# A change to a kernel

A Trainium2 kernel in raw Bass. Each change is traced through the code before it is run; then its result is given, and at the end why.

## The inputs

From the reference program:

~~~python
D_MODEL = 1024
BATCH = 1
SEQ = 256
DEPTH = 2
GRID_W = 64
CTX_LEN = 256
NORM_EPS = 1e-6
RW_HEAD_DIM = 64
RW_DIM = D_MODEL // 2
RW_HEADS = RW_DIM // RW_HEAD_DIM
RW_LORA_W = 32
RW_LORA_A = 32
RW_LORA_G = 96
RW_GN_EPS = 64e-5
RW_COLS = 3 * RW_DIM + 2 * RW_LORA_W + 2 * RW_LORA_A + RW_LORA_G
RW_SPLITS = (RW_DIM, 2 * RW_DIM, 3 * RW_DIM, 3 * RW_DIM + 2 * RW_LORA_W, 3 * RW_DIM + 2 * RW_LORA_W + 2 * RW_LORA_A)
MB_HEAD_DIM = 64
MB_DIM = D_MODEL // 2
MB_HEADS = MB_DIM // MB_HEAD_DIM
MB_GROUPS = 2
MB_STATE = 128
MB_CONV = 5
MB_CHUNK = 128
MB_XBC = MB_DIM + 2 * MB_GROUPS * MB_STATE
MB_COLS = MB_DIM + MB_XBC + 2 * MB_HEADS
MB_SPLITS = (MB_DIM, MB_DIM + MB_XBC)
MIX_IN = RW_COLS + MB_COLS
MIX_OUT = RW_DIM + MB_DIM
NA_HEAD_DIM = 64
NA_HEADS = D_MODEL // NA_HEAD_DIM
NA_KH = 8
NA_KW = 16
NA_QB = 16
NA_KB = 32
D_FF = 2816
N_EXPERTS = 8
TOP_K = 2
CONV_WIDTH = 3
D_CONV = 512
N_DIFF_HEADS = 4
DIFF_QK_DIM = 64
DIFF_V_DIM = 128
N_FOURIER_GROUPS = 8
def setup_inputs(seed=0):
    out = dict(first_inputs(seed))
    for name, value in second_inputs(seed + 1).items():
        if name != "x":
            out[name + "_2"] = value
    return out
def setup_inputs(seed=0):
    import zlib
    import numpy as np
    out = dict(_drawn_inputs(seed))
    spreads = {}
    factors = {'rw_w_up': 5.039,
     'rw_k_k': 2.896,
     'rw_k_a': 2.956,
     'rw_gn_w': 5.097,
     'rw_gn_b': 19.76,
     'mb_conv_b': 4.258,
     'mb_d': 4.603,
     'mb_norm_w': 2.811,
     'na_rpb': 27.257,
     'moe_router_b': 17.977,
     'ctx_2': 3.707,
     'ada_b_2': 5.807,
     'lambda_qk_2': 8.0,
     'subln_g_2': 8.0}
    for name, (base, spread) in spreads.items():
        noise = np.random.default_rng([zlib.crc32(name.encode()), seed]).standard_normal(out[name].shape)
        drawn = base * np.exp(spread * noise) if base else spread * noise
        out[name] = jnp.asarray(drawn.astype(out[name].dtype))
    for name, factor in factors.items():
        out[name] = (out[name] * factor).astype(out[name].dtype)
    return out
~~~

## The kernel

This version passes the check below. Parts that the changes do not touch are left out, as marked.

~~~python
import math
from contextlib import ExitStack
import numpy as np
import concourse.bass as bass
from concourse import mybir
F32 = mybir.dt.float32
ALU = mybir.AluOpType
ACT = mybir.ActivationFunctionType
AX = mybir.AxisListType
P = 128
D = 1024
KT = D // P
TC = 256
TL = 256
T = TC + TL
NCH = T // P
CTX, LAT = slice(0, TC), slice(TC, T)
# ... lines 18 to 20 left out
HD = 64
# ... lines 22 to 25 left out
FF = 2816
FT = FF // P
# ... lines 28 to 33 left out
DECAY = math.exp(-0.5)
CAP, GROUPS_OF = 96, 3
EXTRA = 5
MRING, MCOLS, PART = 14, 1408, 352
DOWN = [(p, c) for p in range(2) for c in range(PART // 32)]
ITEMS = 32 + len(DOWN)
def uses(i):
    return len(range(i % MRING, ITEMS, MRING))
RING = 6
# ... lines 43 to 53 stand in the diff
assert len(GROUP_OF) == ADA * len(LATER) and len(GROUPS) == 1 + FT + KT
CHUNKS, SUMS = 4, 8
COLUMNS = [("b_ada", 96), ("ada_b_2", 96), ("norm_mix", 16), ("norm_ffn", 16), ("norm_final", 8),
           ("c", 8), ("c_ctx", 8), ("c_2", 8), ("c_ctx_2", 8), ("rw_a0", 8), ("rw_k_k", 4),
           ("rw_k_a", 4), ("rw_r_k", 8), ("rw_gn_w", 4), ("rw_gn_b", 4), ("mb_conv_w", 40),
           ("mb_conv_b", 8), ("mb_norm_w", 4), ("mu_prev", 13), ("mu_next", 13), ("ln_g_2", 32),
           ("ln_b_2", 32), ("conv_w_2", 12), ("subln_g_2", 1)]
ROWS = [("mb_dt_bias", 16), ("mb_a_log", 16), ("mb_d", 8), ("moe_router_b", 8), ("lambda_qk_2", 256)]
def offsets(parts):
# ... lines 63 to 83 left out
def constants():
# ... lines 85 to 88 left out
    c["mean"] = np.full((P, P), 1.0 / D)
# ... lines 90 to 92 left out
    c["head"] = i // HD == t // HD
    c["heads"] = i % 32 == 16 * (t // HD)
# ... lines 95 to 105 left out
    n = np.arange(TL)
    ang = 2 * np.pi * ((n[:, None] * n[None, :]) % TL) / TL
    norm = 1 / math.sqrt(TL * P)
    c["dft_c"] = (norm * np.cos(ang)).reshape(2, P, TL).transpose(1, 0, 2).reshape(P, 512)
    c["dft_s"] = (-norm * np.sin(ang)).reshape(2, P, TL).transpose(1, 0, 2).reshape(P, 512)
# ... lines 111 to 129 left out
    return np.ascontiguousarray(
        np.concatenate([np.asarray(c[n], np.float32) for n, _ in CONSTS], 1))
def plan_slots(w):
    slots, first = [], {}
    def add(name, source, k0, kt, cols):
        first[name] = len(slots)
# ... lines 136 to 173 left out
    def did(self, engine, *names):
        self.count[engine] = self.count.get(engine, 0) + 1
        for name in names:
            assert (engine, name) not in self.values, (engine, name)
            self.values[engine, name] = self.count[engine]
        return 1
    def at(self, engine, name):
        return 1 if self.known is None else self.known[engine, name]
# ... lines 182 to 188 left out
def build(nc, w, out, counts, stop="end"):
    did, at, now = counts.did, counts.at, counts.now
    PE, AC, VE, GP = "tensor", "scalar", "vector", "gpsimd"
    PEM, ACM, VEM = "tensor, experts", "scalar, experts", "vector, experts"
    slots, first = plan_slots(w)
    with ExitStack() as ctx:
# ... lines 195 to 199 left out
        def cut(t, start, *dims):
            n = int(np.prod(dims))
            ap = t[:, start:start + n]
            if len(dims) == 2:
                ap = ap.rearrange("p (a b) -> p a b", a=dims[0])
            if len(dims) == 3:
                ap = ap.rearrange("p (a b c) -> p a b c", a=dims[0], b=dims[1])
            if len(dims) == 4:
                ap = ap.rearrange("p (a b c d) -> p a b c d", a=dims[0], b=dims[1], c=dims[2])
            return ap
        consts, cols, rows = sb("consts", NCONST), sb("cols", NCOL), sb("rows", NROW)
        h_t, a_t, mix_t = sb("h", KT * T), sb("a", KT * T), sb("mix", KT * T)
        hT, aT, mix = (cut(t, 0, KT, T) for t in (h_t, a_t, mix_t))
        ring_t = sb("ring", RING * SLOT)
        csil = cut(sb("csil", 32), 0, 2, KT, 2)
        mods = cut(sb("mods", 384), 0, 192, 2)
        gs = cut(sb("gs", 128), 0, 8, KT, 2)
        tmpA, tmpB = sb("tmpA", T), sb("tmpB", T)
        small = sb("small", 800)
        arena = sb("arena", 15872)
        bank = [ctx.enter_context(nc.psum_tensor(f"bank{b}", [P, 512], F32))[:, :] for b in range(8)]
# ... lines 221 to 234 left out
        pe_done, act_done, vec_done = sem("pe_done"), sem("act_done"), sem("vec_done")
        pool_done = sem("pool_done")
# ... lines 237 to 247 left out
        def slot(s):
            kt, width, _ = slots[s]
# ... lines 250 to 294 left out
        of = {"ym": arena, "lora": arena, "w0": arena, "k": arena, "v": arena, "h": h_t, "mix": mix_t}
        of.update({f"ring {i}": ring_t for i in range(1, 6)})
        def take(where, *dims):
# ... lines 298 to 300 left out
            return cut(of[where], start, *dims)
        ex = [take("ym", 2, 258) for _ in range(2)]
# ... lines 303 to 320 left out
        G = cut(arena, 0, FT, T)
        sg = [tmpA, tmpB]
        chunk = [cut(arena, FT * T + 1024 * i, 4, 256) for i in range(CHUNKS)]
        sums = [cut(mix_t, 512 * ((i + 4) % SUMS), 2, 256) for i in range(SUMS)]
        later_rows = arena[:, 15360:15872]
        ROWS_BANK, TURNED_BANK = 6, 7
        q1 = cut(arena, 0, KT, TL)
        k1 = cut(mix_t, 0, KT, T)
        v1 = cut(arena, 2048, NCH, D)
        rb = cut(arena, 6144, 16, 6 * GRID_W)
        prt = [arena[:, 12288 + T * i:12288 + T * i + T] for i in range(7)] + [tmpA]
        pr = [prt[0:2], prt[2:4]]
        pt = [[cut(t, 0, NCH, P) for t in prt[i:i + 2]] for i in (4, 6)]
        negmax, esum, rsum = (cut(small, 32 * i, 16, 2) for i in range(3))
        rspread, o1 = a_t[:, 0:256], cut(a_t, 2048, KT, TL)
# ... lines 336 to 347 left out
        lg, gates, ge, rank, chosen = (cut(small, 16 * i, 2, NE) for i in range(5))
        cmp_, cm2 = cut(small, 80, 2, NE, NE), cut(small, 208, 2, NE, NE)
        mx, sm = small[:, 336:338], small[:, 338:340]
        place = cut(small, 340, 2, NE)
        over, order = small[:, 356:372], small[:, 372:388]
        posb, gateb = cut(small, 388, 2, 14), cut(small, 416, 2, 14)
        which, w_pick, info = cut(small, 444, EXTRA, 16), cut(small, 524, EXTRA, 16), small[:, 604:620]
        place_past = cut(small, 620, 2, 2, NE)
        gb = cut(arena, 0, 4, TL)
        gc = cut(arena, 1024, 4, TL)
        vp = cut(arena, 2048, 4, TL + 2)
        q2, k2 = cut(arena, 3080, 4, TL), cut(arena, 4104, 4, T)
# ... lines 360 to 364 left out
        neg2, sum2, rec2 = (cut(small, 300 + 16 * i, 8, 2) for i in range(3))
        ratio2, ss2, scale2 = (small[:, 348 + 8 * i:356 + 8 * i] for i in range(3))
        rt = cut(arena, 12296, 2, TL)
        pd = cut(arena, 12808, 2, T)
        lamv = small[:, 0:8]
        lprod = cut(small, 16, 4, 64)
        G2 = cut(arena, 0, F2T, TL)
        fab = cut(arena, 0, 2, KT, 256)
        MODULATED = {0: (0, 0, 0), 1: (0, 0, 3), 2: (0, 1, 0), 3: (0, 1, 3), 5: (1, 0, 0),
                     7: (1, 0, 3), 9: (1, 1, 0), 11: (1, 1, 3), 13: (1, 0, 0)}
        GS = {0: 0, 1: 1, 2: 2, 3: 3, 5: 4, 7: 5, 9: 6, 11: 7, 13: 4}
        AFFINE = {6: 0, 8: 8, 10: 16, 12: 24}
        CENTRED = {st: hT if st == 13 else aT for st in (5, 6, 7, 8, 9, 10, 11, 12, 13)}
# ... lines 378 to 383 stand in the diff
        def _(sy):
            ada_src = w["w_ada"][0].rearrange("(k p) n -> p k n", p=P)
            sy.dma_start(cols, w["cols"]).then_inc(cols_in, 16)
            sy.dma_start(hT[:, :, CTX], w["ctxT"].rearrange("(k p) n -> p k n", p=P)).then_inc(h_in, 16)
            sy.dma_start(hT[:, :, LAT], w["xT"].rearrange("(k p) n -> p k n", p=P)).then_inc(h_in, 16)
            sy.dma_start(consts[:, 0:EARLY], w["consts"][:, 0:EARLY]).then_inc(consts_in, 16)
            for k in range(KT):
                sy.dma_start(ada_first[k], ada_src[:, k, 0:ADA_COLS]).then_inc(ada_in[k], 16)
# ... lines 392 to 398 left out
            def load(s):
# ... lines 400 to 402 left out
                else:
                    sy.wait_ge(pe_done, at(PE, ("slot", old)))
                sy.dma_start(slot(s), slots[s][2]).then_inc(w_full[s % RING], 16)
# ... lines 406 to 414 left out
            def tile_of(s):
                if first["ffn"] <= s < first["ffn2"]:
                    return 2 * ((s - first["ffn"]) // 2) + 1
                if s < first["mix_out"]:
                    return -2
                return FT + s - first["ffn2"] if first["ffn2"] <= s < first["qkv"] else -1
            chunks_in = 0
            s = 0
            while s < len(slots):
# ... lines 424 to 444 left out
                if s == first["ffn"]:
                    sy.wait_ge(pe_done, at(PE, ("y", 15)))
                    for sl, name in ((CTX, "ctxT"), (LAT, "xT")):
                        sy.dma_start(hT[:, :, sl], w[name].rearrange("(k p) n -> p k n", p=P)
# ... lines 449 to 458 left out
                if s == first["qkv"] + RING:
                    sy.wait_ge(pe_done, at(PE, ("ffn out", KT - 1)))
                    sy.wait_ge(vec_done, at(VE, ("chunk", 2 * len(GROUP_OF) - 1)))
                    sy.dma_start(rb.rearrange("p h n -> p (h n)"), w["bias"]).then_inc(bias_in, 16)
                if s == first["moe"]:
                    for old in range(s - RING, s):
                        sy.wait_ge(pe_done, at(PE, ("slot", old)))
# ... lines 466 to 506 left out
        def _(pe):
            mm = nc.tensor.matmul
            def full(s):
                pe.wait_ge(w_full[s % RING], filled(s))
                return slot(s)
# ... lines 512 to 518 left out
            def two_in(name, st, acc, last, b):
                pe.wait_ge(pool_done, at(GP, (name, st)))
# ... lines 521 to 545 left out
            def product(name, s0, n_slots, rhs, sl, banks, before, of=None, then=None):
                n = sl.stop - sl.start
                j = 0
                for s in range(s0, s0 + n_slots):
                    ws = full(s)
                    for t in range(2):
                        b = banks[j % len(banks)]
                        if j >= len(banks):
                            before(j - len(banks))
                        for k in range(KT):
                            if j == 0 and of is not None:
                                normed(of, k)
                            i = mm(bank[b][:, 0:n], ws[:, k, t * P:t * P + P], rhs[:, k, sl],
                                   start=(k == 0), stop=(k == KT - 1))
                        marks = [(name, j)] + ([("slot", s)] if t else [])
                        i.then_inc(pe_done, did(PE, *marks))
                        if then is not None and j:
                            then(j - 1)
                        j += 1
                if then is not None:
                    then(j - 1)
# ... lines 567 to 595 left out
            ws = full(first["zg"])
# ... lines 597 to 602 left out
            i.then_inc(pe_done, did(PE, ("zg", 0), ("slot", first["zg"])))
            full(first["zg"] + 1)
            full(first["dt"])
            for c in range(NCH):
# ... lines 607 to 609 left out
                i.then_inc(pe_done, did(PE, ("zg dt", c), *([("slot", first["zg"] + 1), ("slot", first["dt"])]
# ... lines 611 to 619 left out
            def rkv_tile(n, ks=range(KT)):
                s, m = first["rkv"] + n // 2, 96 if RKV[n] == 13 else P
                ws = full(s)
# ... lines 623 to 625 left out
                if k == KT - 1:
                    i.then_inc(pe_done, did(PE, ("rkv", n), *([("slot", s)] if n % 2 else [])))
# ... lines 628 to 663 left out
            for d in range(2):
                for step in range(NCH):
# ... lines 666 to 680 left out
                    pe.wait_ge(vec_done, at(VE, ("shift", u)))
# ... lines 682 to 686 left out
                    if u == 6:
                        pe.wait_ge(vec_done, at(VE, ("mods", 1)))
# ... lines 689 to 714 left out
            pe.wait_ge(vec_done, at(VE, "kk var"))
            ada_turned(2)
            pe.wait_ge(vec_done, at(VE, ("shift", 8)))
# ... lines 718 to 723 left out
            pe.wait_ge(vec_done, at(VE, ("mods", 2)))
            rkv_tile(11)
            def upwards(n):
# ... lines 727 to 734 left out
                for d in range(2):
                    ws, as_ = slice(32 * d, 32 * d + 32), slice(64 + 32 * d, 96 + 32 * d)
# ... lines 737 to 743 left out
            pe.wait_ge(vec_done, at(VE, ("shift", 9)))
# ... lines 745 to 748 left out
            pe.wait_ge(vec_done, at(VE, ("shift", 12)))
# ... lines 750 to 753 left out
            pe.wait_ge(vec_done, at(VE, ("shift", 13)))
# ... lines 755 to 761 left out
            for j in range(4):
                pe.wait_ge(act_done, at(AC, ("vt", j)))
                if j < 2:
                    pe.wait_ge(pool_done, at(GP, ("rk", j)))
# ... lines 766 to 836 left out
            for u, (d, c, pg) in enumerate(UNITS):
# ... lines 838 to 918 left out
                for jj in range(2):
                    for q in range(2):
                        i = mm(bank[5][:, P * jj + HD * q:P * jj + HD * q + HD],
                               bb[u % 2][:, 2 * q + jj, P:2 * P], us[:, jj, HD * q:HD * q + HD],
                               start=False, stop=True, skip_group_check=True)
                i.then_inc(pe_done, did(PE, ("y", u)))
            def mix_part(j, ks):
                sl = first["mix_out"] + j // 2
                ws = full(sl)
                for k in ks:
# ... lines 929 to 931 left out
                    i = mm(bank[MIX_BANKS[j % 5]], ws[:, k, j % 2 * P:j % 2 * P + P], src,
                           start=(k == 4), stop=(k == 3), skip_group_check=True)
                if ks[-1] == 3:
                    i.then_inc(pe_done, did(PE, ("mix out", j), *([("slot", sl)] if j % 2 else [])))
# ... lines 936 to 942 left out
            for j in range(KT):
                if j >= 5:
                    pe.wait_ge(vec_done, at(VE, ("mix res", j - 5)))
                    mix_part(j, (4, 5, 6, 7))
                mix_part(j, (0, 1, 2, 3))
            squares_two(1, slice(0, T))
            def sum_up(g):
                for q in QUADS_OF[g]:
                    of, m = q // 6, q % 6
                    if of and m == 0:
                        pe.wait_ge(act_done, at(AC, ("later rows", of - 1)))
# ... lines 954 to 959 left out
                    i.then_inc(pe_done, did(PE, ("summed", q)))
            def turn_later(g):
                if g in LAYER_AT:
                    of = LAYER_AT.index(g)
                    pe.wait_ge(act_done, at(AC, ("later rows", of)))
                    if of:
                        pe.wait_ge(vec_done, at(VE, ("later", of - 1)))
                    turned(("later", of), lambda m: later_rows[:, m * P:m * P + P], TURNED_BANK)
            for j in range(FT):
                for i_, kind in enumerate(("ffn1", "ffn3")):
                    s = first[kind, j // 2]
                    ws = full(s)
# ... lines 972 to 974 left out
                    for k in range(KT):
                        if j == 0 and i_ == 0:
                            normed(1, k)
                        i = mm(bank[2 * t + i_], ws[:, k, t * P:t * P + P], aT[:, k, :],
                               start=(k == 0), stop=(k == KT - 1))
                    i.then_inc(pe_done, did(PE, (kind, "tile", j), *([("slot", s)] if t else [])))
# ... lines 981 to 984 left out
            pe.wait_ge(vec_done, at(VE, ("gu", FT - 1)))
            for n in range(KT):
                s = first["ffn2"] + n
                ws = full(s)
                if n >= 4:
                    pe.wait_ge(vec_done, at(VE, ("ffn res", n - 4)))
                for k in range(FT):
                    i = mm(bank[2 + n % 4], ws[:, k, :], G[:, k, :], start=(k == 0), stop=(k == FT - 1))
                i.then_inc(pe_done, did(PE, ("ffn out", n), ("slot", s)))
                sum_up(FT + n)
# ... lines 995 to 1009 stand in the diff
                ws = full(s)
                for c in range(NCH):
                    if n >= 2:
                        pe.wait_ge(act_done, at(AC, ("v1", n - 2)))
                    for k in range(KT):
                        i = mm(bank[3 + n % 2][:, 0:256], aT[:, k, c * P:c * P + P], ws[:, k, :],
                               start=(k == 0), stop=(k == KT - 1))
                    i.then_inc(pe_done, did(PE, ("v1", n), *([("slot", s)] if c == 3 else [])))
                    n += 1
            pe.wait_ge(act_done, at(AC, ("v1", 15)))
            pe.wait_ge(act_done, at(AC, ("k1", 7)))
            def scores(u):
                j, qt = NA_UNITS[u]
                for q in range(2):
                    hp = slice(64 * q, 64 * q + 64)
                    if u >= 2:
                        pe.wait_ge(act_done, at(AC, ("exp1", u - 2, q)))
                    i = mm(bank[2 * (u % 2) + q], q1[hp, j, qt * P:qt * P + P], k1[hp, j, :],
# ... lines 1028 to 1035 left out
            def values(u):
# ... lines 1037 to 1041 left out
                for q in range(2):
                    i = mm(bank[7][HD * q:HD * q + HD, o:o + P], rsum[:, u, q:q + 1].broadcast_to([P, HD]), ident,
# ... lines 1044 to 1049 left out
                for m in range(NCH):
                    for q in range(2):
                        hd = 2 * j + q
                        i = mm(bank[6][HD * q:HD * q + HD, o:o + P], v1[:, m, hd * HD:hd * HD + HD],
# ... lines 1054 to 1065 left out
            pe.wait_ge(pool_done, at(GP, ("norm mean", 13)))
# ... lines 1067 to 1073 left out
            product("na out", first["na_out"], 4, o1, slice(0, TL), [4, 5],
                    lambda j: pe.wait_ge(vec_done, at(VE, ("na res", j))), then=beside)
# ... lines 1076 to 1080 left out
            ws = router_w
            for c in range(2):
                for k in range(KT):
                    if c == 0:
                        normed(3, k)
                    i = mm(bank[1][:, 8 * c:8 * c + 8], aT[:, k, TC + c * P:TC + c * P + P],
                           ws[:, k, :], start=(k == 0), stop=(k == KT - 1), skip_group_check=True)
# ... lines 1088 to 1128 left out
            def expert_block(e, mark):
# ... lines 1130 to 1140 left out
                for p in range(2):
                    for k in range(KT):
                        ws = [landed(16 * p + 2 * k + i) for i in range(2)]
# ... lines 1144 to 1161 left out
                for n, (p, c) in enumerate(DOWN):
                    ws = landed(32 + n)
# ... lines 1164 to 1204 left out
            def context_keys(j):
                ws = full(first["kv2"] + j // 2)
# ... lines 1207 to 1212 left out
            def context_values(c):
                for half in range(2):
                    ws = full(first["kv2"] + 2 + half)
# ... lines 1216 to 1235 left out
            for j in range(4):
                s = first["kv2"] + j // 2
                ws = full(s)
# ... lines 1239 to 1245 left out
                i.then_inc(pe_done, did(PE, ("k2", j), *([("slot", s)] if j % 2 else [])))
            for n in range(4):
                half, c = n // 2, 2 + n % 2
                s = first["kv2"] + 2 + half
                ws = full(s)
# ... lines 1251 to 1254 left out
                i.then_inc(pe_done, did(PE, ("v2", n), *([("slot", s)] if c == 3 else [])))
# ... lines 1256 to 1295 left out
            for i in range(2):
                pe.wait_ge(vec_done, at(VE, ("o2 scaled", i)))
# ... lines 1298 to 1306 left out
            def mlp(i, st):
# ... lines 1308 to 1311 left out
                product(("mlp1", i), first["mlp1", i], 16, aT, LAT, [2, 3],
                        lambda j: pe.wait_ge(vec_done, at(VE, ("relu2", i, j))), of=st)
                pe.wait_ge(vec_done, at(VE, ("relu2", i, F2T - 1)))
                for n in range(KT):
                    if n >= 2:
                        pe.wait_ge(vec_done, at(VE, (("mlp", i), n - 2)))
                    for half in range(2):
                        s = first["mlp2", i, n, half]
                        ws = full(s)
# ... lines 1321 to 1323 left out
                        j.then_inc(pe_done, did(PE, ("slot", s), *([(("mlp", i), n)] if half else [])))
# ... lines 1325 to 1359 left out
        def _(ac):
# ... lines 1361 to 1369 left out
            def root(st, sl):
                n = sl.stop - sl.start
                ac.wait_ge(vec_done, at(VE, ("var", st)))
                act(tmpB[:, 0:n], tmpA[:, 0:n], ACT.Sqrt).then_inc(act_done, did(AC, ("sqrt", st)))
# ... lines 1374 to 1377 left out
            def norm(st, sl):
                root(st, sl)
                if st == 0:
                    ac.wait_ge(pe_done, at(PE, ("ada", KT - 1)))
                    ada_rows_out(0)
                    ac.wait_ge(vec_done, at(VE, ("gs", 0)))
                apply(st, sl)
            def apply(st, sl):
                for k in range(KT):
                    ac.wait_ge(vec_done, at(VE, ("norm", st, k)))
                    for s in range(2):
                        if SEQS[s].start < sl.start or SEQS[s].stop > sl.stop:
                            continue
                        dst, bias = aT, 0.0
                        if st in MODULATED:
                            scale, bias = gs[:, GS[st], k, s:s + 1], mod(*MODULATED[st], k, s)
                        elif st in AFFINE:
                            dst = hT
                            scale = col("ln_g_2", AFFINE[st] + k)
                            bias = col("ln_b_2", AFFINE[st] + k)
                        else:
                            dst, scale = hT, col("norm_final", k)
                        src = hT if st == 13 else aT
                        act(dst[:, k, SEQS[s]], src[:, k, SEQS[s]], ACT.Identity, bias=bias,
                            scale=scale).then_inc(act_done, did(AC, ("norm", st, k, s)))
            def copy(name, dst, src, scale=1.0):
                act(dst, src, ACT.Copy, scale=scale).then_inc(act_done, did(AC, name))
# ... lines 1405 to 1431 left out
            act(flat, small[:, 0:64], ACT.Abs).then_inc(act_done, did(AC, "abs"))
            ac.wait_ge(act_done, now(AC))
            act(flat, flat, ACT.Exp, scale=-1.0).then_inc(act_done, did(AC, "exp abs"))
            ac.wait_ge(act_done, now(AC))
            act(flat, flat, ACT.Ln, bias=1.0).then_inc(act_done, did(AC, "ln"))
# ... lines 1437 to 1455 left out
            act(small[:, 256:320], small[:, 192:256], ACT.Exp).then_inc(act_done, did(AC, "ecs"))
            for u in range(8):
# ... lines 1458 to 1462 left out
                if 2 <= u < 6:
                    ac.wait_ge(vec_done, at(VE, ("shift", u)))
# ... lines 1465 to 1470 left out
            ac.wait_ge(vec_done, at(VE, "kk var"))
            act(kk_var, kk_var, ACT.Sqrt).then_inc(act_done, did(AC, "kk root"))
# ... lines 1473 to 1478 left out
            act(small[:, 424:432], small[:, 416:424], ACT.Sqrt).then_inc(act_done, did(AC, "rs_m"))
            def in_context(n):
# ... lines 1481 to 1484 left out
                for d in range(2):
                    ac.wait_ge(act_done, at(AC, ("ic", d, n)))
                    act(kd[d][:, n, :], ic[d][:, n, :], ACT.Identity, bias=less_ka[:, n:n + 1],
                        scale=col("rw_k_a", n)).then_inc(act_done, did(AC, ("kd 0", d, n)))
# ... lines 1489 to 1508 left out
            def decays(u):
                if u >= 2:
                    ac.wait_ge(vec_done, at(VE, ("state 1", u - 2)))
                for jj in range(2):
# ... lines 1513 to 1515 left out
                    act(ei[:, jj, :], bank[jj][:, 0:P], ACT.Exp, scale=-1.0
                        ).then_inc(act_done, did(AC, ("ei", u, jj)))
            def out_of(name, u, b, dst):
                ac.wait_ge(pe_done, at(PE, (name, u)))
                copy((name, u), dst, cut(bank[b], 0, 4, P))
            def power_out(name, u, i):
                for p in range(2):
                    ac.wait_ge(pe_done, at(PE, (name, u, p)))
                    copy((name, u, p), ED[i][:, p, 0:256], bank[POWER_BANK[p]][:, 0:256])
            def bridge_out(u, lv):
                for p in range(2):
                    ac.wait_ge(pe_done, at(PE, ("Z", u, lv, p)))
                    copy(("Z", u, lv, p), zt[:, 2 * p:2 * p + 2, :], cut(bank[POWER_BANK[p]], 0, 2, P))
# ... lines 1529 to 1531 left out
            for u in range(len(UNITS)):
# ... lines 1533 to 1541 left out
                copy(("xs", u), xs, cut(bank[0], 0, 2, P))
# ... lines 1543 to 1545 left out
                copy(("us", u), us, cut(bank[0], 0, 2, P))
                if not last:
                    power_out("E2", u + 1, 1)
            ac.wait_ge(vec_done, at(VE, "yr var"))
            act(small[:, 96:128], small[:, 64:96], ACT.Sqrt).then_inc(act_done, did(AC, "yr root"))
            for j in range(4):
                ac.wait_ge(pe_done, at(PE, ("yr turned", j)))
                act(mix[:, j, :], bank[5 + j % 2], ACT.Identity, scale=col("rw_gn_w", j),
                    bias=col("rw_gn_b", j)).then_inc(act_done, did(AC, ("gn", j)))
            def first_parts(ns):
                for n in ns:
                    ac.wait_ge(chunk_full[2 * n % CHUNKS], 16 * (2 * n // CHUNKS + 1))
                    if n >= SUMS:
                        ac.wait_ge(pe_done, at(PE, ("summed", (n - SUMS) // 4)))
                    for s in range(2):
                        copy(("first part", n, s), sums[n % SUMS][:, s, :], chunk[2 * n % CHUNKS][:, 0, :],
                             csil[:, LATER[n // ADA][0], 0, s:s + 1])
            for k in range(KT):
                ac.wait_ge(vec_done, at(VE, ("mix res", k)))
                square(1, slice(0, T), k)
                if k >= 4:
                    first_parts(EARLY_PAIRS[k - 4])
            norm(1, slice(0, T))
            first_parts(pairs_of(1))
            def later_rows_out(g):
                if g in LAYER_AT:
                    of = LAYER_AT.index(g)
                    if of:
                        ac.wait_ge(pe_done, at(PE, ("later", of - 1)))
                    ac.wait_ge(pe_done, at(PE, ("summed", 6 * of + 5)))
                    copy(("later rows", of), later_rows, bank[ROWS_BANK])
            for j in range(FT):
                ac.wait_ge(pe_done, at(PE, ("ffn1", "tile", j)))
                if j >= 2:
                    ac.wait_ge(vec_done, at(VE, ("gu", j - 2)))
                act(sg[j % 2], bank[2 * (j % 2)], ACT.Silu).then_inc(act_done, did(AC, ("sg", j)))
                later_rows_out(j)
                first_parts(pairs_of(j + 2))
            for k in range(KT):
                later_rows_out(FT + k)
                ac.wait_ge(vec_done, at(VE, ("ffn res", k)))
                square(2, slice(0, T), k)
# ... lines 1588 to 1597 stand in the diff
            for n in range(16):
                ac.wait_ge(pe_done, at(PE, ("v1", n)))
                copy(("v1", n), v1[:, n % 4, 256 * (n // 4):256 * (n // 4) + 256],
                     bank[3 + n % 2][:, 0:256])
            def weights(u):
                for q in range(2):
                    ac.wait_ge(vec_done, at(VE, ("m1", u, q)))
                    act(pr[u % 2][q], bank[2 * (u % 2) + q], ACT.Exp, bias=negmax[:, u, q:q + 1],
                        accum_out=esum[:, u, q:q + 1]).then_inc(act_done, did(AC, ("exp1", u, q)))
            weights(0)
            for u in range(len(NA_UNITS)):
                if u + 1 < len(NA_UNITS):
                    weights(u + 1)
                for q in range(2):
                    ac.wait_ge(pe_done, at(PE, ("pt1", u, q)))
                    copy(("pt1", u, q), pt[u % 2][q], cut(bank[4 + q], 0, NCH, P))
# ... lines 1614 to 1616 left out
            for k in range(KT):
                if k == 5:
                    root(13, CTX)
                ac.wait_ge(vec_done, at(VE, ("na res", k)))
# ... lines 1621 to 1623 left out
            act(small[:, 32:48], small[:, 32:48], ACT.Exp).then_inc(act_done, did(AC, "ge"))
            for n in range(4):
                ac.wait_ge(pe_done, at(PE, ("atok", n)))
                copy(("atok", n), atok[:, n // 2, 512 * (n % 2):512 * (n % 2) + 512], bank[2 + n])
            apply(13, CTX)
# ... lines 1629 to 1632 left out
            act(small[:, 700:701], ident[:, 0:1], ACT.Copy).then_inc(ac_moe, per)
# ... lines 1634 to 1653 left out
            squares_after(4, LAT, "moe res")
# ... lines 1655 to 1657 left out
            for h in range(2):
                ac.wait_ge(pe_done, at(PE, ("k2 ctx", h)))
                copy(("k2 ctx", h), k2[:, 2 * h:2 * h + 2, CTX], cut(bank[6 + h], 0, 2, 256))
            for c in range(2):
                ac.wait_ge(pe_done, at(PE, ("v2 ctx", c)))
                copy(("v2 ctx", c), v2[:, c, :], bank[5 - c])
            for j in range(4):
                ac.wait_ge(pe_done, at(PE, ("k2", j)))
                copy(("k2", j), k2[:, j, LAT], bank[2 + j % 2][:, 0:TL])
            for n in range(4):
                ac.wait_ge(pe_done, at(PE, ("v2", n)))
                copy(("v2", n), v2[:, 2 + n % 2, 256 * (n // 2):256 * (n // 2) + 256],
                     bank[5 - n % 2][:, 0:256])
            ac.wait_ge(vec_done, at(VE, "vp edge 1"))
            for j in range(16):
                ac.wait_ge(pe_done, at(PE, ("in2", j)))
                src = bank[2 + j % 2][:, 0:TL]
                if j < 4:
                    copy(("in2", j), gc[:, j, :], src)
# ... lines 1677 to 1680 left out
                else:
                    copy(("in2", j), gb[:, j - 12, :], src)
            ac.wait_ge(vec_done, at(VE, "lam sums"))
            act(lamv[:, 2:4], lamv[:, 0:2], ACT.Exp).then_inc(act_done, did(AC, "lam"))
            def weights2(w_):
                for cp in range(2):
                    ac.wait_ge(vec_done, at(VE, ("m2", w_, cp)))
                    act(p2[:, w_ % 2, cp, :], bank[2 * (w_ % 2) + cp], ACT.Exp, bias=neg2[:, w_, cp:cp + 1],
# ... lines 1689 to 1694 left out
            for w_ in range(len(DIFF_UNITS)):
# ... lines 1696 to 1698 left out
                copy(("pt2", w_), pt2[:, w_ % 2, :, :], cut(bank[4 + w_ % 2], 0, NCH, P))
# ... lines 1700 to 1705 left out
            copy("o_attn 0", mix[:, 4:8, TC:TC + P], cut(bank[0], 0, 4, P), col("subln_g_2", 0))
# ... lines 1707 to 1714 left out
            for n in range(8):
                ac.wait_ge(pe_done, at(PE, ("fab", n)))
                copy(("fab", n), fab[:, n // 4, 2 * (n % 4):2 * (n % 4) + 2, :],
                     bank[2 + n % 2].rearrange("p (a b) -> p a b", a=2))
            for g in range(KT):
                ac.wait_ge(pe_done, at(PE, ("fm", g)))
                copy(("fm", g), mix[:, g, LAT], bank[4 + g % 2][:, 0:TL])
# ... lines 1722 to 1728 left out
        def _(gp):
            G = nc.gpsimd
            for j, spare in ((0, 1), (1, 3)):
                gp.wait_ge(vec_done, at(VE, ("kd", 1, j)))
                G.tensor_scalar(kdka[:, j, :], kd[0][:, j, :], col("rw_r_k", j), None, ALU.mult
                                ).then_inc(pool_done, did(GP, ("rk 0", j)))
                G.tensor_scalar(kdka[:, spare, :], kd[1][:, j, :], col("rw_r_k", 4 + j), None, ALU.mult
                                ).then_inc(pool_done, did(GP, ("rk 1", j)))
                gp.wait_ge(pool_done, at(GP, ("rk 1", j)))
                G.tensor_tensor(kdka[:, j, :], kdka[:, j, :], kdka[:, spare, :], ALU.add
                                ).then_inc(pool_done, did(GP, ("rk 2", j)))
                gp.wait_ge(pool_done, at(GP, ("rk 2", j)))
                G.tensor_tensor(kdka[:, j, :], kdka[:, j, :], r_[:, j, :], ALU.mult
                                ).then_inc(pool_done, did(GP, ("rk", j)))
            gp.wait_ge(pe_done, at(PE, ("rk", 3)))
            G.memset(state, 0.0).then_inc(pool_done, did(GP, "state 0"))
            def sum_of(name, st, dst, tile, arrived, n=KT - 1):
                for k in range(1, n):
                    if k == 1:
                        arrived(0)
                    else:
                        gp.wait_ge(pool_done, at(GP, (name, st, k - 1)))
                    arrived(k)
                    G.tensor_tensor(dst, dst if k > 1 else tile(0), tile(k), ALU.add
                                    ).then_inc(pool_done, did(GP, (name, st) if k == n - 1 else (name, st, k)))
            def sum_of_squares(st, sl):
                sum_of("norm sum", st, SQUARES[st][:, 0, sl], lambda k: SQUARES[st][:, k, sl],
                       lambda k: gp.wait_ge(act_done, at(AC, ("square", st, k))))
            def sum_of_residuals(st):
                sum_of("norm mean", st, partial, lambda k: hT[:, k, LAT],
# ... lines 1759 to 1764 stand in the diff
            for st in (6, 8, 10, 12):
                sum_of_residuals(st)
        @block.vector
        def _(ve):
            V = nc.vector
            def wide(ap, *shape):
                return ap.broadcast_to([P, *shape])
            def centre(st, sl):
                n = sl.stop - sl.start
                ve.wait_ge(pe_done, at(PE, ("norm mean", st)))
                for k in range(KT):
                    V.tensor_tensor(CENTRED[st][:, k, sl], hT[:, k, sl], bank[2 if st == 13 else 1][:, 0:n],
                                    ALU.subtract).then_inc(vec_done, did(VE, ("centre", st, k)))
            def variance(st, sl):
                n = sl.stop - sl.start
                ve.wait_ge(pe_done, at(PE, ("norm sum", st)))
# ... lines 1781 to 1791 stand in the diff
                    V.tensor_tensor(dst[:, k, sl], src[:, k, sl], tmpA[:, 0:n], ALU.mult
                                    ).then_inc(vec_done, did(VE, ("norm", st, k)))
            def norm(st, sl):
                if st in CENTRED:
                    centre(st, sl)
                variance(st, sl)
                scaled(st, sl)
            def op(name, ins):
                ins.then_inc(vec_done, did(VE, name))
                ve.wait_ge(vec_done, now(VE))
            def residual(name, j, src, gate, seqs):
                for s in seqs:
                    part = src[:, SEQS[s]] if len(seqs) == 2 else src
                    V.scalar_tensor_tensor(hT[:, j, SEQS[s]], part, mod(*gate, j, s), hT[:, j, SEQS[s]],
# ... lines 1806 to 1811 left out
            def ada_out(r):
                ve.wait_ge(pe_done, at(PE, ("ada turned", r)))
                V.tensor_tensor(mods[:, 16 * r:16 * r + 16, :].rearrange("p (t q) c -> p q t c", q=4),
                                cut(bank[6], 0, 4, 4, 2),
                                wide(col("b_ada", 16 * r, 16).rearrange("p (t q) -> p q t", q=4)[:, :, :, None],
                                     4, 4, 2), ALU.add).then_inc(vec_done, did(VE, ("mods", r)))
            def scales(stages):
                ve.wait_ge(vec_done, now(VE))
                for st in stages:
                    b, layer, piece = MODULATED[st]
                    at0 = 96 * b + 48 * layer + 8 * (piece + 1)
                    g = GS[st]
                    if b:
                        V.tensor_scalar(gs[:, g, :, :], mods[:, at0:at0 + 8, :], 1.0, None, ALU.add
                                        ).then_inc(vec_done, did(VE, ("gs", g)))
                    else:
                        w_ = col("norm_ffn" if piece else "norm_mix", 8 * layer, 8)
                        V.scalar_tensor_tensor(gs[:, g, :, :], mods[:, at0:at0 + 8, :], 1.0,
                                               wide(w_[:, :, None], 8, 2), ALU.add, ALU.mult
                                               ).then_inc(vec_done, did(VE, ("gs", g)))
# ... lines 1832 to 1847 left out
            def columns_out(g):
                if g not in LAYER_AT:
                    return
                of = LAYER_AT.index(g)
                b, layer = LATER[of]
                ve.wait_ge(pe_done, at(PE, ("later", of)))
                for c in range(4):
                    s_, half = c // 2, c % 2
                    src = cut(bank[TURNED_BANK], c * P, 4, 32)[:, :, 0:6].rearrange("p t m -> p m t")
                    base = 96 * b + 48 * layer
                    dst = mods[:, base + half:base + 48:2, s_].rearrange("p (m t) -> p m t", t=4)
                    add = cols[:, COL[("b_ada", "ada_b_2")[b]] + 48 * layer + half:
                               COL[("b_ada", "ada_b_2")[b]] + 48 * layer + 48:2]
                    V.tensor_tensor(dst, src, add.rearrange("p (m t) -> p m t", t=4), ALU.add
                                    ).then_inc(vec_done, did(VE, ("later", of) if c == 3 else ("later part", of, c)))
                scales(([2, 3], [5, 7], [9, 11])[of])
            ve.wait_ge(cols_in, 16)
            norm(0, slice(0, T))
# ... lines 1866 to 1873 left out
            def shift(n):
# ... lines 1875 to 1885 left out
                op(("shift", n), V.scalar_tensor_tensor(dst[:, :, 0:TC - 1], z[:, :, 1:TC], next_,
                                                        dst[:, :, 0:TC - 1], ALU.mult, ALU.add))
# ... lines 1888 to 1928 left out
            for d in range(2):
# ... lines 1930 to 1933 left out
                if d == 0:
                    ve.wait_ge(pe_done, at(PE, "cs"))
                    V.tensor_copy(small[:, 192:256], bank[6][:, 0:64]).then_inc(vec_done, did(VE, "cs"))
# ... lines 1937 to 1980 left out
                        op(("st", u), V.tensor_tensor(cut(st_m, 0, 8, HD), cut(st_m, 0, 8, HD),
                                                      wide(etot[:, :, None], 8, HD), ALU.mult))
# ... lines 1983 to 1988 left out
            ve.wait_ge(act_done, at(AC, "kk root"))
# ... lines 1990 to 2043 left out
            ve.wait_ge(pool_done, at(GP, ("rk 2", 1)))
# ... lines 2045 to 2049 left out
            def decayed(u, part):
# ... lines 2051 to 2065 left out
                if part == 4:
                    if u == 0:
                        ve.wait_ge(pool_done, at(GP, "state 0"))
# ... lines 2069 to 2193 left out
            yh = yt.rearrange("p c (h n) -> p (c h) n", n=HD)
            sq = cut(arena, 11328, 32, HD)
            m_, v_h, rt_ = small[:, 32:64], small[:, 64:96], small[:, 96:128]
            op("yr sum", V.tensor_reduce(m_, yh, AX.X, ALU.add))
            op("yr mean", V.tensor_scalar(m_, m_, 1.0 / HD, None, ALU.mult))
            op("yr centre", V.tensor_tensor(yh, yh, wide(m_[:, :, None], 32, HD), ALU.subtract))
            op("yr sq", V.tensor_tensor(sq, yh, yh, ALU.mult))
            op("yr ss", V.tensor_reduce(v_h, sq, AX.X, ALU.add))
            op("yr var", V.tensor_scalar(v_h, v_h, 1.0 / HD, GN_EPS, ALU.mult, ALU.add))
            ve.wait_ge(act_done, at(AC, "yr root"))
            op("yr rstd", V.reciprocal(m_, rt_))
            op("yr norm", V.tensor_tensor(yh, yh, wide(m_[:, :, None], 32, HD), ALU.mult))
# ... lines 2206 to 2211 left out
            for j in range(KT):
                ve.wait_ge(pe_done, at(PE, ("mix out", j)))
                residual("mix res", j, bank[MIX_BANKS[j % 5]], (0, 0, 2), (0, 1))
                if j >= 4:
                    products_by_partition(EARLY_PAIRS[j - 4])
            norm(1, slice(0, T))
            products_by_partition(pairs_of(1))
            for j in range(FT):
                ve.wait_ge(act_done, at(AC, ("sg", j)))
                ve.wait_ge(pe_done, at(PE, ("ffn3", "tile", j)))
                V.tensor_tensor(G[:, j, :], sg[j % 2], bank[2 * (j % 2) + 1], ALU.mult
                                ).then_inc(vec_done, did(VE, ("gu", j)))
                if j:
                    columns_out(j - 1)
                products_by_partition(pairs_of(j + 2))
            for n in range(KT):
                ve.wait_ge(pe_done, at(PE, ("ffn out", n)))
# ... lines 2229 to 2238 stand in the diff
            op("rb", V.tensor_tensor(flat, flat, wide(const("out_win", 64)[:, None, :], 96, 64), ALU.add))
            def maxima(u):
                j, qt = NA_UNITS[u]
                i0 = (2 - 2 * qt) * GRID_W
                ve.wait_ge(pe_done, at(PE, ("s1", u)))
                for q in range(2):
                    s_lat = bank[2 * (u % 2) + q][:, LAT]
                    V.tensor_tensor(s_lat, s_lat, rb[:, 2 * j + q, i0:i0 + TL], ALU.add
# ... lines 2247 to 2270 left out
            for j in range(KT):
                ve.wait_ge(pe_done, at(PE, ("na out", j)))
                residual("na res", j, bank[4 + j % 2][:, 0:TL], (0, 1, 2), (1,))
                if j == 4:
                    variance(13, CTX)
                if j == 5:
                    scaled(13, CTX)
# ... lines 2278 to 2322 left out
            V.memset(small[:, 701:702], 0.0).then_inc(ve_moe, per)
            for i in range(2):
                op(("order part", i), V.tensor_tensor(cmp_[:, i], cut(const("first", 64), 0, NE, NE),
                                                      wide(over[:, None, NE * i:NE * i + NE], NE, NE), ALU.mult))
# ... lines 2327 to 2331 left out
                op(("which", i), V.scalar_tensor_tensor(which[:, i, :], order, float(i), over,
                                                        ALU.is_equal, ALU.mult))
# ... lines 2334 to 2403 left out
            V.memset(vp[:, :, TL + 1:TL + 2], 0.0).then_inc(vec_done, did(VE, "vp edge 1"))
# ... lines 2405 to 2460 left out
            for i in range(2):
                V.tensor_tensor(o2[:, 4 * i:4 * i + 4, :], cut(bank[6 + i], 0, 4, P),
                                wide(scale2[:, i::2][:, :, None], 4, P), ALU.mult
                                ).then_inc(vec_done, did(VE, ("o2 scaled", i)))
# ... lines 2465 to 2545 left out
~~~

## The check

Each version is built for the chip and then run in the instruction-level simulator with its race detector on. The run must end, and the outputs must be finite and agree with the reference within bounds. A version can fail by a data race, a semaphore race, a deadlock, NaN or inf, wrong values, a read of memory that it has not written, or a refusal by the build. The simulator fills memory that was never written with NaN and refuses most reads of bytes that still belong to an earlier tile.

## Change 1, to the kernel above

~~~diff
--- before.py
+++ after.py
@@ -43,11 +43,11 @@
 SLOT = FT * P
 ADA = 24
 LATER = [(0, 1), (1, 0), (1, 1)]
-GROUPS = [3] + [3 if j % 4 == 3 else 2 for j in range(FT)] + [3, 3, 3, 3, 2, 2, 2, 2]
+GROUPS = [2] + [3 if j % 4 == 3 else 2 for j in range(FT)] + [3, 3, 3, 3, 3, 2, 2, 2]
 GROUP_OF = [g for g, n in enumerate(GROUPS) for _ in range(n)]
 QUADS = len(GROUP_OF) // 4
 QUADS_OF = [[q for q in range(QUADS) if GROUP_OF[4 * q + 3] == g] for g in range(len(GROUPS))]
-EARLY_PAIRS = ((0,), (1,), (2,), ())
+EARLY_PAIRS = ((0,), (1,), (), ())
 def pairs_of(g):
     return [n for n, group in enumerate(GROUP_OF) if group == g]
 LAYER_AT = [GROUP_OF[ADA * (of + 1) - 1] for of in range(len(LATER))]
@@ -378,6 +378,11 @@
         SQUARES = {st: aT if st in (0, 1, 2, 4) else mix for st in range(14)}
         SUM_BANK = {st: {4: 4, 13: 3}.get(st, 0) for st in range(14)}
         partial = tmpB[:, TL:T]
+        raw_q = cut(mix_t, KT * T - KT * (TL + 1), KT, TL + 1)
+        shift_q = small[:, 700:708]
+        Q_BANKS = (1, 2, 3, 4)
+        def raw_query(k):
+            return raw_q[:, (k + 1) % KT, :]
         RESIDUALS = {6: "out2", 8: ("mlp", 0), 10: "fourier", 12: ("mlp", 1)}
         block = ctx.enter_context(nc.Block())
         @block.sync
@@ -995,15 +1000,32 @@
                 turn_later(FT + n - 1)
             sum_up(FT + KT)
             turn_later(FT + KT - 1)
+            def query(j, ks=range(KT)):
+                s = first["qkv"] + j // 2
+                ws = full(s)
+                if j >= len(Q_BANKS):
+                    pe.wait_ge(vec_done, at(VE, ("q1 raw", j - len(Q_BANKS))))
+                for k in ks:
+                    if j == 0 and k == 0:
+                        pe.wait_ge(pool_done, at(GP, ("raw query", KT - 2)))
+                    if j == 0 and k == KT - 1:
+                        pe.wait_ge(vec_done, at(VE, "raw query"))
+                    i = mm(bank[Q_BANKS[j % len(Q_BANKS)]][:, 0:TL + 1], ws[:, k, j % 2 * P:j % 2 * P + P],
+                           raw_query(k), start=(k == 0), stop=(k == KT - 1))
+                if ks[-1] == KT - 1:
+                    i.then_inc(pe_done, did(PE, ("q1", j), *([("slot", s)] if j % 2 else [])))
+            pe.wait_ge(vec_done, at(VE, "query shift"))
+            query(0, range(KT - 1))
             squares_two(2, slice(0, T))
+            query(0, range(KT - 1, KT))
             turn_later(FT + KT)
-            pe.wait_ge(vec_done, at(VE, ("var", 2)))
-            product("q1", first["qkv"], 4, aT, LAT, [1, 2],
-                    lambda j: pe.wait_ge(act_done, at(AC, ("q1", j))), of=2)
-            pe.wait_ge(act_done, at(AC, ("q1", 7)))
+            for j in range(1, KT):
+                query(j)
+            for n in range(4, 6):
+                pe.wait_ge(vec_done, at(VE, ("q1 raw", n)))
             pe.wait_ge(vec_done, at(VE, ("later", 2)))
             product("k1", first["qkv"] + 4, 4, aT, slice(0, T), [1, 2],
-                    lambda j: pe.wait_ge(act_done, at(AC, ("k1", j))))
+                    lambda j: pe.wait_ge(act_done, at(AC, ("k1", j))), of=2)
             n = 0
             for half in range(4):
                 s = first["qkv"] + 8 + half
@@ -1588,10 +1610,21 @@
                 if k + 1 < KT:
                     first_parts(pairs_of(FT + k + 2))
             later_rows_out(FT + KT)
-            norm(2, slice(0, T))
+            root(2, slice(0, T))
+            def query_shift(j):
+                ac.wait_ge(pe_done, at(PE, ("q1", j)))
+                copy(("q1 shift", j), shift_q[:, j:j + 1], bank[Q_BANKS[j % len(Q_BANKS)]][:, TL:TL + 1],
+                     HD ** -0.5)
+            query_shift(0)
+            query_shift(1)
+            apply(2, slice(0, T))
             for j in range(KT):
-                ac.wait_ge(pe_done, at(PE, ("q1", j)))
-                copy(("q1", j), q1[:, j, :], bank[1 + j % 2][:, 0:TL], HD ** -0.5)
+                if j >= 2:
+                    query_shift(j)
+                ac.wait_ge(vec_done, at(VE, ("q1 raw", j)))
+                ac.wait_ge(act_done, at(AC, ("q1 shift", j)))
+                act(q1[:, j, :], q1[:, j, :], ACT.Identity, bias=shift_q[:, j:j + 1], scale=HD ** -0.5
+                    ).then_inc(act_done, did(AC, ("q1", j)))
             for j in range(KT):
                 ac.wait_ge(pe_done, at(PE, ("k1", j)))
                 copy(("k1", j), k1[:, j, :], bank[1 + j % 2])
@@ -1759,6 +1792,12 @@
                        lambda k: gp.wait_ge(vec_done, at(VE, (RESIDUALS[st], k))))
             sum_of_squares(1, slice(0, T))
             sum_of_squares(2, slice(0, T))
+            gp.wait_ge(pe_done, at(PE, ("summed", 16)))
+            gp.wait_ge(vec_done, at(VE, ("gs", GS[2])))
+            for k in range(KT - 1):
+                gp.wait_ge(vec_done, at(VE, ("ffn res", k)))
+                G.tensor_scalar(raw_query(k)[:, 0:TL], hT[:, k, LAT], gs[:, GS[2], k, 1:2], None, ALU.mult
+                                ).then_inc(pool_done, did(GP, ("raw query", k)))
             sum_of("norm mean", 13, tmpB[:, CTX], lambda k: hT[:, k, CTX], lambda k: gp.wait_ge(ctx2_in, 16), KT)
             sum_of_squares(13, CTX)
             sum_of_squares(3, LAT)
@@ -1781,11 +1820,13 @@
                 V.tensor_scalar(tmpA[:, 0:n], bank[SUM_BANK[st]][:, 0:n],
                                 LN_EPS if st in CENTRED else RMS_EPS, None, ALU.add
                                 ).then_inc(vec_done, did(VE, ("var", st)))
-            def scaled(st, sl):
+            def scaled(st, sl, first_=None):
                 n = sl.stop - sl.start
                 ve.wait_ge(act_done, at(AC, ("sqrt", st)))
                 V.reciprocal(tmpA[:, 0:n], tmpB[:, 0:n]).then_inc(vec_done, did(VE, ("rstd", st)))
                 ve.wait_ge(vec_done, now(VE))
+                if first_ is not None:
+                    first_()
                 src = CENTRED[st] if st in CENTRED else hT
                 dst = hT if st == 13 else aT
                 for k in range(KT):
@@ -2229,10 +2270,27 @@
                 residual("ffn res", n, bank[2 + n % 4], (0, 0, 5), (0, 1))
                 if n + 1 < KT:
                     products_by_partition(pairs_of(FT + n + 2))
-                columns_out(FT + n - 1)
+                if n + 1 < KT:
+                    columns_out(FT + n - 1)
+            ve.wait_ge(pe_done, at(PE, ("summed", QUADS - 1)))
+            V.tensor_scalar(raw_query(KT - 1)[:, 0:TL], hT[:, KT - 1, LAT], gs[:, GS[2], KT - 1, 1:2], None, ALU.mult
+                            ).then_inc(vec_done, did(VE, "raw query"))
+            _, layer2, piece2 = MODULATED[2]
+            shift2 = mods[:, 48 * layer2 + 8 * piece2:48 * layer2 + 8 * piece2 + KT, 1]
+            V.tensor_copy(raw_q[:, 0, TL:TL + 1], shift2[:, KT - 1:KT]).then_inc(vec_done, did(VE, "query shift 7"))
+            V.tensor_copy(raw_q[:, 1:KT, TL], shift2[:, 0:KT - 1]).then_inc(vec_done, did(VE, "query shift"))
+            columns_out(FT + KT - 2)
             columns_out(FT + KT - 1)
-            norm(2, slice(0, T))
+            def query(j):
+                ve.wait_ge(pe_done, at(PE, ("q1", j)))
+                ve.wait_ge(act_done, at(AC, ("q1 shift", j)))
+                V.tensor_tensor(q1[:, j, :], bank[Q_BANKS[j % len(Q_BANKS)]][:, 0:TL], tmpA[:, LAT], ALU.mult
+                                ).then_inc(vec_done, did(VE, ("q1 raw", j)))
+            variance(2, slice(0, T))
+            scaled(2, slice(0, T), lambda: [query(j) for j in range(2)])
             columns_out(FT + KT)
+            for j in range(2, KT):
+                query(j)
             ve.wait_ge(bias_in, 16)
             flat = rb.rearrange("p h (r k) -> p (h r) k", k=GRID_W)
             op("rb 0", V.tensor_tensor(flat, flat, wide(const("win", 64)[:, None, :], 96, 64), ALU.mult))
~~~

### Trace

1. Hunks in order.
 - GROUPS and EARLY_PAIRS: modulation pairs move between groups.
 - Definitions: `raw_q` in `mix_t`, `shift_q` in `small`, `Q_BANKS` 1 to 4.
 - PE: the q1 product becomes `query(j)` on 257 columns of un-normalised input. The `var 2` and ACT `q1 7` waits go, and `of=2` moves to k1.
 - ACT: `norm(2)` becomes root, two shifts, apply. q1 is finished in place.
 - GP: seven `raw query` multiplies.
 - VE `scaled`: a callback after rstd.
 - VE main: raw row 7, shift copies, `query(j)`.

2. Group counts. New: 2 + (17·2 + 5·3 = 49) + (5·3 + 3·2 = 21) = 72 = 24·3, with 1+22+8 = 31 groups, so both asserts hold. Group 0 is pairs 0 and 1, which EARLY_PAIRS still issues. Pair 23 falls in g10, 47 in g21 and 71 in g30, so LAYER_AT = [10, 21, 30]; the middle entry was 20. VE reaches `columns_out(21)` at n=0 of the ffn-out loop, and PE reaches `turn_later(FT + n - 1)` = 21 at n=0. ACT reaches `later_rows_out(21)` at j=21, and its quad 11 (pairs 44-47) is in g21. No PE wait before that turn needs a later VE instruction. No cycle appears.

3. Memory of `raw_q`. Start 4096 − 8·257 = 2040, end 4096. `sums[i]` is at 512·((i+4)%8): i=0..3 at 2048-4095, i=7 at 1536-2047. Pairs 64-67 (quad 16) use the former and pair 71 (quad 17) the latter. GP writes k=0..6 into rows 1..7, from 2297 up, after `("summed", 16)`. VE writes row 0 (2040-2296) and every TL column after `("summed", QUADS - 1)`, quad 17. Does GP overlap pair 71? No, its first element is past 2047. `k1` covers all of `mix_t`, but ACT writes k1 only after PE k1, and PE matmuls complete in program order after the queries.

4. Algebra. The old input is h·rstd·gs + shift. The new path gives (Σ h·gs·W)·rstd, then ACT forms q1·s + shift·s with s = HD^-0.5, and `shift_q` already carries s. `shift2` is mods rows 48..55, column 1, matching MODULATED[2] = (0,1,0). Row 0 takes k=7 and rows 1..7 take 0..6, matching `(k + 1) % KT`. `gs` index 2 is written in `columns_out(10)` and GP waits for it. The values are right if the reads are ordered.

5. PSUM. 257 fp32 fit one bank. ffn out used banks 2 to 5; `query(1)` on bank 2 follows the PE wait on VE `query shift`, which comes after every `ffn res`. `query(4)` on bank 1 waits `q1 raw 0`, and VE waited `q1 shift 0` before that, so both readers are finished. k1 on banks 1 and 2 waits raw 4 and 5. v1 on banks 3 and 4 needs raw 6 and 7: k1 j=2 waits ACT `("k1", 0)`, which follows all ACT q1 work. The split group of `query(0)` sits in bank 1 while `squares_two(2)` uses bank 0, so its bits survive.

6. Deadlock around `scaled`. VE after rstd waits PE q1 0 and 1 and ACT shifts 0 and 1. ACT issues those after root and before apply. PE reaches q1 1 after squares, the turn (needs ACT `later rows 2`, issued before root) and query 0. Then VE norms, `columns_out(30)`, query 2; ACT apply, shift 2. PE query 4 needs only raw 0. The last, query 7, needs raw 3. It progresses.

7. Removed waits. `var 2` guarded bank 0; its next writer, a score, comes after ACT v1 15, itself after sqrt 2. ACT `q1 7` is covered for scores by the wait on ACT `("k1", 7)`. The k1 product's `of=2` gates aT. `tmpA[:, LAT]` is stable until later units, and the reciprocal is followed by `ve.wait_ge(vec_done, now(VE))`. `shift_q` at 700-707 is clear of `place_past`, which ends at 652, and ACT waits its own `q1 shift` before the bias read.

8. New hT reads. GP waits `("ffn res", k)` for each k ≤ 6. For k=7 VE reads `hT[:, KT - 1, LAT]` in "raw query". The writer is VE's own `residual("ffn res", 7, ...)`, whose second `scalar_tensor_tensor` writes `hT[:, 7, LAT]`. What lies between? At n=7 products are skipped (`n + 1 < KT` false), `columns_out` is skipped too, and only `ve.wait_ge(pe_done, at(PE, ("summed", QUADS - 1)))` remains.

9. Does that PE wait imply `ffn res 7`? PE's waits on residuals go up to n−4 = 3. Quad 17 needs pairs 68-71; their VE products come from `pairs_of(FT + n + 2)`, last at n=6 (g30), issued before residual 7. ACT's first parts for g30 come at k=6. So summed 17 can be reached with residual 7 still in flight, and it orders nothing about it. The tail of `residual` is left out; its printed part is a bare instruction, not `op(...)`, and its former consumers went through ACT square and PE, needing no own wait.

10. Does VE's queue order suffice? The Trainium skill's VectorE page states that the DRAIN does not make a same-engine read-after-write safe: a following op was measured reading the tail of the previous op's output stale, and a semaphore between the two removes it. The kernel follows this in `op`, in `scales` and after the reciprocal. Here the dependent read directly follows its writer with no `vec_done` wait. The two shift copies read mods written long before, and they are clean.

11. Weighing. Ring slots, banks, algebra and cross-engine waits close. The open place is VE "raw query" reading `hT[:, 7, LAT]` immediately after residual 7 without a wait on `vec_done`. The residual's unseen tail could still hold one. The forecast is a data race reported at that read.

Verdict before the run: it fails with a data race (chance of passing: 28 in 100).

### Result

The version failed with a data race.

~~~text
RaceCondition: Single-core race (core 0)
READ(h) without proper synchronization with prior op WRITE(h) which is DVE instruction #2095, but this READ is only synchronized with DVE instructions through #2093.
Prior Instruction I-21210 : DVE TensorScalarPtr out=[dt.float32@h_set+3840:[[4096, 128], [1, 256]]] in=[dt.float32@bank5_set+256:[[512, 128], [1, 256]], dt.float32@mods_set+95:[[384, 128], [1, 1]], dt.float32@h_set+3840:[[4096, 128], [1, 256]]] op0=AluOpType.mult reverse0=False op1=AluOpType.add reverse1=False apply_transpose=False is_tensor_scalar_addr=False is_scalar_tensor_tensor=True is_tensor_tensor_scan=False negate_second_output=False  update:S[vec_done]++1
Current Instruction I-21212 : DVE TensorScalarPtr wait:S[pe_done]>=737 out=[dt.float32@mix_set+2040:[[4096, 128], [1, 256]]] in=[dt.float32@h_set+3840:[[4096, 128], [1, 256]], dt.float32@gs_set+47:[[128, 128], [1, 1]]] op0=AluOpType.mult reverse0=False op1=AluOpType.bypass reverse1=False apply_transpose=False is_tensor_scalar_addr=False is_scalar_tensor_tensor=False is_tensor_tensor_scan=False negate_second_output=False  update:S[vec_done]++1
~~~

## Trying a fix

Steps 8 to 11 found this fault. I-21210 is `residual("ffn res", 7, ...)` writing `hT[:, 7, LAT]` at h+3840 as DVE #2095; I-21212 is "raw query", reading it with only `pe_done` 737, which covers DVE through #2093. A wait on VE's own count before that read is needed.

~~~diff
--- before.py
+++ after.py
@@ -2274,4 +2274,5 @@
                     columns_out(FT + n - 1)
             ve.wait_ge(pe_done, at(PE, ("summed", QUADS - 1)))
+            ve.wait_ge(vec_done, now(VE))
             V.tensor_scalar(raw_query(KT - 1)[:, 0:TL], hT[:, KT - 1, LAT], gs[:, GS[2], KT - 1, 1:2], None, ALU.mult
                             ).then_inc(vec_done, did(VE, "raw query"))
~~~

At the new line `now(VE)` counts everything VE has issued, including both halves of residual 7, so "raw query" is ordered after the write at h+3840. The wait needs only earlier VE work, adds no increment and cannot close a cycle. The shift copies read older `mods`, and `query(j)` reads `tmpA` after the wait behind the reciprocal. The remaining risk is a second fault in left-out lines, such as a DMA or a later reader of `mix_t` or `small`. Chance of passing: 85 in 100.

The patched version passed the check.

The pass confirms that the Vector engine's own wait closes the race; the patched version was not run on a chip. It cures the fault: at that point `now(VE)`, whose definition is left out, likely equals the count of `("ffn res", KT - 1)`, so naming that mark there would do the same. It keeps the whole change.

## Why change 1 failed

A read has to be synchronized with the prior write even on one engine. The message shows that the check demands it, and the Trainium skill's page on VectorE states that the DRAIN does not supply it on the chip.

Before the change, `hT[:, 7, LAT]` went from the residual to ACT's `square(2, ...)` behind a wait on `("ffn res", k)`. The Vector engine's own later read, the multiply in `scaled`, came after `ve.wait_ge(vec_done, now(VE))` behind the reciprocal.

A chip is exposed too: that page reports stale tails measured between consecutive Vector instructions without a semaphore. Whether this pair would lose data, given the PE wait's delay, was not run.

The trace in hindsight. The forecast of a data race was right, and steps 8 to 10, which decided it, hold. Recounting gives 72 pairs, 31 groups, layer ends at 10, 21 and 30, and `raw_q` at 2040 to 4096, as the trace has them. Steps 9 and 11 left open whether the unprinted tail of `residual` held a wait; the message settles that none covered the write. Step 2's conclusion about cycles rested partly on left-out PE lines. The patched version keeps the new groups, banks and split query, and its pass supports steps 2 to 7.

To carry over. When a change adds or moves up a Vector read of data that the Vector engine wrote, look for a wait that covers that write: one on `vec_done`, or one on another engine's work that itself waited for the write.
